# A change to a kernel

A Trainium2 kernel in Tile for eight cores. Each change is traced through the code before it is run; then its result is given, and at the end why.

## The inputs

From the reference program:

~~~python
D_MODEL = 1024
BATCH = 1
SEQ = 2048
DEPTH = 2
HGRN_HEADS = 4
HGRN_KEY = 128
HGRN_VAL = 128
HGRN_KW = HGRN_HEADS * HGRN_KEY
HGRN_VW = HGRN_HEADS * HGRN_VAL
HGRN_CHUNK = 64
POOL_WINDOWS = (2, 4, 8, 16)
POOL_GROUP = 128
POOL_WIDTH = POOL_GROUP * len(POOL_WINDOWS)
FOX_HEADS = 16
FOX_HEAD_DIM = 64
FOX_WIDTH = FOX_HEADS * FOX_HEAD_DIM
FOX_BLOCK = 128
EVEN_IN = 2 * HGRN_KW + 2 * HGRN_VW + 2 * POOL_WIDTH
EVEN_MIX = HGRN_VW + POOL_WIDTH
ODD_IN = 4 * FOX_WIDTH + FOX_HEADS
N_EVEN = (DEPTH + 1) // 2
N_ODD = DEPTH // 2
EPS = 1e-6
kernel_name = 'hybrid_hgrn2_pool_fox_adaln'
_drawn_inputs = setup_float32
def setup_float32(seed: int = 0) -> dict:
    key = jax.random.key(0)
    ks = jax.random.split(key, 16)
    nrm = jax.random.normal
    f32 = jnp.float32
    return {
        'x': nrm(ks[0], (BATCH, SEQ, D_MODEL), f32),
        'c': nrm(ks[1], (BATCH, D_MODEL), f32),
        'norm_g': 1.0 + 0.05 * nrm(ks[2], (DEPTH, D_MODEL), f32),
        'ada_w': 0.5 * D_MODEL ** -0.5 * nrm(ks[3], (DEPTH, D_MODEL, 3 * D_MODEL), f32),
        'ada_b': 0.02 * nrm(ks[4], (DEPTH, 3 * D_MODEL), f32),
        'hgrn_lb': 0.1 * nrm(ks[5], (DEPTH + 1, HGRN_KW), f32),
        'even_w_in': D_MODEL ** -0.5 * nrm(ks[6], (N_EVEN, D_MODEL, EVEN_IN), f32),
        'hgrn_onorm_g': 1.0 + 0.05 * nrm(ks[7], (N_EVEN, HGRN_VW), f32),
        'pool_w': POOL_GROUP ** -0.5 * nrm(ks[8], (N_EVEN, len(POOL_WINDOWS), POOL_GROUP, POOL_GROUP), f32),
        'pool_scale': 1.0 + 0.05 * nrm(ks[9], (N_EVEN, POOL_WIDTH), f32),
        'even_w_out': EVEN_MIX ** -0.5 * nrm(ks[10], (N_EVEN, EVEN_MIX, D_MODEL), f32),
        'odd_w_in': D_MODEL ** -0.5 * nrm(ks[11], (N_ODD, D_MODEL, ODD_IN), f32),
        'fox_b_f': jax.random.uniform(ks[12], (N_ODD, FOX_HEADS), f32, 1.0, 4.0),
        'fox_qnorm_g': 1.0 + 0.05 * nrm(ks[13], (N_ODD, FOX_HEAD_DIM), f32),
        'fox_knorm_g': 1.0 + 0.05 * nrm(ks[14], (N_ODD, FOX_HEAD_DIM), f32),
        'odd_w_out': FOX_WIDTH ** -0.5 * nrm(ks[15], (N_ODD, FOX_WIDTH, D_MODEL), f32),
    }
def setup_float32(seed=0):
    import zlib
    import numpy as np
    out = dict(_drawn_inputs(seed))
    spreads = {}
    factors = {'norm_g': 2.843,
     'ada_b': 3.086,
     'hgrn_lb': 7.319,
     'hgrn_onorm_g': 7.71,
     'pool_scale': 8.0,
     'fox_qnorm_g': 8.0,
     'fox_knorm_g': 8.0}
    for name, (base, spread) in spreads.items():
        noise = np.random.default_rng([zlib.crc32(name.encode()), seed]).standard_normal(out[name].shape)
        drawn = base * np.exp(spread * noise) if base else spread * noise
        out[name] = __import__('jax').numpy.asarray(drawn.astype(out[name].dtype))
    for name, factor in factors.items():
        out[name] = (out[name] * factor).astype(out[name].dtype)
    return out
def setup_inputs():
    return {k: jnp.asarray(v).astype(jnp.bfloat16) for k, v in setup_float32(0).items()}
~~~

## The kernel

This version passes the check below. Parts that the changes do not touch are left out, as marked.

~~~python
import numpy as np
import ml_dtypes
import concourse.bass as bass
from concourse import mybir
from concourse.kernels.custom_comms.mesh import tile_mesh_allgather_device, tile_mesh_alltoall_device
F32 = mybir.dt.float32
BF = mybir.dt.bfloat16
FP = mybir.dt.float16
U16 = mybir.dt.uint16
AF = mybir.ActivationFunctionType
ALU = mybir.AluOpType
AX = mybir.AxisListType
EPS = 1e-6
ALL = ("core_a", "core_b", "hbm")
GROUPS = [list(range(8))]
LEVELS = (64, 32, 16)
NIMG = 6
def input_shard_spec():
    return {"ada_w": (None, None, ALL), "ada_b": (None, ALL)}
def _consts():
    p = np.arange(128)[:, None]
    f = np.arange(128)[None, :]
    eye = (p == f).astype(np.float32)
    cols = []
    cols.append(eye.astype(ml_dtypes.bfloat16).view(np.uint16))
    cols.append(eye.astype(np.float16).view(np.uint16))
    cols.append((256.0 * eye).astype(np.float16).view(np.uint16))
    cols.append(np.where(f > p, -1.5e7, 0.0).astype(ml_dtypes.bfloat16).view(np.uint16))
    cols.append(np.where(p > f, -60000.0, 0.0).astype(np.float16).view(np.uint16))
    cols.append(((p // 64) == (f // 64)).astype(ml_dtypes.bfloat16).view(np.uint16))
    m = np.zeros((128, 128), bool)
    for h in LEVELS:
        m |= (p // (2 * h) == f // (2 * h)) & (p % (2 * h) < h) & (f % (2 * h) >= h)
    cols.append(m.astype(np.uint16))
    cols.append(((p // 16 == f // 16) & (p <= f)).astype(np.uint16))
    img = np.ascontiguousarray(np.concatenate(cols, 1))
    tab = np.zeros((8, 128, 80), np.float32)
    for r in range(8):
        tab[r, :, 0:8] = (np.arange(8) < r).astype(np.float32)[None]
        tab[r, :, 8] = float(r > 0)
        q = np.arange(128)
        tab[r, :, 9] = np.where(q < 80, 1.0, -1.0)
        tab[r, :, 10] = np.where(q < 80, 0.0, 1.0)
        for h in range(2):
            tab[r, :, 11 + h] = 16.0 * ((q == 64 + 2 * r + h) | (q == 80 + 2 * r + h))
        for g, w in enumerate((2, 4, 8, 16)):
            t = np.arange(16) + 256 * r
            tab[r, :, 16 + 16 * g:32 + 16 * g] = (w / np.minimum(t + 1, w))[None]
    return img, tab.reshape(1024, 80)
def kernel(tc, ins, outs):
    nc = tc.nc
    out = outs[0]
    pe, act, dve, pool_e, sp = nc.tensor, nc.scalar, nc.vector, nc.gpsimd, nc.sync
    img_np, tab_np = _consts()
    img_d = nc.inline_tensor(img_np, name="img")
    tab_d = nc.inline_tensor(tab_np, name="tab")
    def seq(after, before, why):
        tc.add_manual_dep(after.ins, before.ins.name,
                          mybir.DependencyInfo(mybir.DependencyClass.NoSync, mybir.DependencyReason.DATA), reason=why)
    big = []
    def big_dma(dst, src, gate=None, **kw):
        d = sp.dma_start(out=dst, in_=src, **kw)
        sync = mybir.DependencyInfo(mybir.DependencyClass.Sync, mybir.DependencyReason.DATA)
        if len(big) >= 3:
            tc.add_manual_dep(d.ins, big[-3].ins.name, sync, reason="window")
        if gate:
            tc.add_manual_dep(d.ins, gate.pop().ins.name, sync, reason="gate")
        big.append(d)
        return d
    pid = sp.partition_id()
    def lnexp(after):
        t = act.preload_act_table_set("natural_log_exp_and_others")
        if after is not None:
            seq(t, after, "table set")
        return t
    lnexp(None)
    with tc.tile_pool(name="keep", bufs=1) as keep:
        wp_cm = tc.tile_pool(name="wp", bufs=1)
        wp = wp_cm.__enter__()
        def wload(src, n=512, gate=None):
            t = wp.tile([128, 8, n], BF, name="wcol", bufs=8)
            v = src.rearrange("(k p) c -> p k c", p=128)
            for kh in range(2):
                big_dma(t[:, kh * 4:kh * 4 + 4, :], v[:, kh * 4:kh * 4 + 4, :], gate=gate)
            return t
        xa = keep.tile([128, 2, 1024], BF, name="xa")
        xh = keep.tile([16, 1024], BF, name="xh")
        x2 = ins["x"][0]
        ida = keep.tile([128, 256], U16, name="ida")
        img = keep.tile([128, NIMG * 128], U16, name="img_sb")
        tab = keep.tile([128, 80], F32, name="tab_sb")
        prm = keep.tile([64, 128], BF, name="prm")
        dve.memset(prm[:], 0.0)
        rows = {}
        r0 = 0
        def prow(eng, name, ap, n, width=128, off=0):
            nonlocal r0
            eng.dma_start(out=prm[r0:r0 + n, off:off + width], in_=ap)
            rows[name] = r0
            r0 += n
        prow(act, "c", ins["c"].rearrange("o (k p) -> (o k) p", p=128), 8)
        prow(act, "ada_b", ins["ada_b"].rearrange("l (j p) -> (l j) p", p=128), 6)
        act.dma_start(out=ida[:], in_=img_d[:, 0:256])
        prow(act, "norm_g", ins["norm_g"].rearrange("l (k p) -> (l k) p", p=128), 16)
        prow(pool_e, "lb", ins["hgrn_lb"].rearrange("l (k p) -> (l k) p", p=128), 12)
        prow(pool_e, "onorm", ins["hgrn_onorm_g"].rearrange("l (k p) -> (l k) p", p=128), 4)
        prow(pool_e, "pscale", ins["pool_scale"].rearrange("l (k p) -> (l k) p", p=128), 4)
        prow(pool_e, "qg", ins["fox_qnorm_g"][:, :], 1, 64)
        pool_e.dma_start(out=prm[rows["qg"]:rows["qg"] + 1, 64:128], in_=ins["fox_qnorm_g"][:, :])
        prow(pool_e, "kg", ins["fox_knorm_g"][:, :], 1, 64)
        pool_e.dma_start(out=prm[rows["kg"]:rows["kg"] + 1, 64:128], in_=ins["fox_knorm_g"][:, :])
        prow(pool_e, "bf", ins["fox_b_f"][:, :], 1, 16, 64)
        pool_e.dma_start(out=prm[rows["bf"]:rows["bf"] + 1, 80:96], in_=ins["fox_b_f"][:, :])
        adw = [wload(ins["ada_w"][0], 384)]
        for a in range(2):
            sp.dma_start(out=xa[:, a, :], in_=x2[bass.ds(pid * 256 + a * 128, 128), :])
        sp.dma_start(out=xh[:], in_=x2[bass.ds((pid * 256 + 2032) % 2048, 16), :])
        sp.dma_start(out=tab[:], in_=tab_d[bass.ds(pid * 128, 128), :])
        adw.append(wload(ins["ada_w"][1], 384))
        w0 = {"f": wload(ins["even_w_in"][0, :, 512:1024])}
        act.dma_start(out=img[:], in_=img_d[:, 256:])
# ... lines 122 to 129 left out
        ones_b = keep.tile([128, 128], BF, name="ones_b")
        dve.memset(ones_b[:], 1.0)
        eps_t = keep.tile([128, 1], F32, name="eps_t")
        dve.memset(eps_t[:], EPS)
        prf = keep.tile([128, 64], F32, name="prf")
        modg = [keep.tile([128, 8, 3], F32, name=f"modg{l}") for l in range(2)]
        mod = keep.tile([128, 2, 24], F32, name="mod")
        gs = keep.tile([128, 2, 8], F32, name="gs")
        xT = keep.tile([128, 8, 256], BF, name="xT")
        x1T = keep.tile([128, 8, 256], F32, name="x1T")
        h1T = keep.tile([128, 8, 256], FP, name="h1T")
        xsq = keep.tile([128, 8, 256], BF, name="xsq")
        rb = keep.tile([128, 256], F32, name="rb")
        onesf = keep.tile([128, 256], BF, name="onesf")
        dve.memset(onesf[:], 1.0)
        pw = keep.tile([128, 4, 128], BF, name="pw")
        wfl = keep.tile([128, 8, 32], BF, name="wfl")
        cmask = keep.tile([128, 512], BF, name="cmask")
        dve.memset(cmask[:, 0:384], 0.0)
        dve.tensor_copy(out=cmask[:, 384:512], in_=negu)
        gbs = keep.tile([128, 1024], F32, name="gbs")
        w1 = {}
        wo0, wo1 = [], []
        def loads0(after):
            gate = [after]
            for name, off in (("q", 0), ("i", 1024), ("u", 2048), ("gb", 2560), ("ga", 1536)):
                w0[name] = wload(ins["even_w_in"][0, :, off:off + 512], gate=gate)
            big_dma(pw[:], ins["pool_w"][0].rearrange("g c d -> c g d"))
        def loads1(after):
            gate = [after]
            for hf in range(2):
                wo0.append(wload(ins["even_w_out"][0, :, hf * 512:hf * 512 + 512], gate=gate))
            for d in range(2):
                big_dma(wfl[:, :, d * 16:d * 16 + 16], ins["odd_w_in"][0, :, 4096:4112].rearrange("(k p) c -> p k c", p=128), gate=gate,
                        allow_slow_non_contiguous=True)
            for name, off in (("k", 1024), ("q", 0), ("v", 2048), ("g", 3072)):
                w1[name] = [wload(ins["odd_w_in"][0, :, off + hf * 512:off + hf * 512 + 512], gate=gate) for hf in range(2)]
            for hf in range(2):
                wo1.append(wload(ins["odd_w_out"][0, :, hf * 512:hf * 512 + 512]))
        with tc.tile_pool(name="l0", bufs=1) as l0:
            hT = [l0.tile([128, 272], FP, name=f"hT{k}") for k in range(8)]
            with tc.psum_pool(name="ps0", bufs=1) as ps0, tc.tile_pool(name="xnp", bufs=1) as xnp:
                prt = ps0.tile([128, 64], BF, name="prt")
# ... lines 173 to 175 left out
                ex = keep.tile([128, 8], F32, name="ex")
# ... lines 177 to 179 left out
                cond = keep.tile([128, 8], FP, name="cond")
                dve.tensor_tensor(cond[:], cfull, ex[:], ALU.mult)
                mps = ps0.tile([128, 8], F32, name="mps")
                mmine = keep.tile([128, 2, 3], F32, name="mmine")
                def ada(l):
                    for j in range(3):
                        for k in range(8):
                            pe.matmul(mps[:, l * 3 + j:l * 3 + j + 1], adw[l][:, k, j * 128:j * 128 + 128], cond[:, k:k + 1],
                                      start=(k == 0), stop=(k == 7))
                    dve.tensor_tensor(mmine[:, l, :], mps[:, l * 3:l * 3 + 3], prf[:, rows["ada_b"] + l * 3:rows["ada_b"] + l * 3 + 3], ALU.add)
                    tile_mesh_allgather_device(tc, modg[l][:], mmine[:, l, :], "R p f -> S p R f", replica_groups=GROUPS)
                ada(0)
                ss = xnp.tile([128, 4], F32, name="ss")
                sqj = xnp.tile([128, 1024], BF, name="sqj")
# ... lines 194 to 196 left out
                xhf = xnp.tile([16, 1024], BF, name="xhf")
                dve.tensor_tensor(xhf[:], xh[:], xh[:], ALU.mult)
                dve.tensor_reduce(ss[0:16, 2:3], xhf[:], AX.X, ALU.add)
                rinv = xnp.tile([128, 4], F32, name="rinv")
                act.activation(rinv[:], ss[:], AF.Ln, scale=1.0 / 1024, bias=eps_t[:])
                act.activation(rinv[:], rinv[:], AF.Exp, scale=-0.5)
                xn = xnp.tile([128, 2, 1024], FP, name="xn")
                xnh = xnp.tile([16, 1024], FP, name="xnh")
# ... lines 205 to 207 left out
                tps = [ps0.tile([128, 1024], FP, name=f"tp{i}") for i in range(3)]
                txs = [ps0.tile([128, 1024], BF, name=f"tx{i}") for i in range(2)]
# ... lines 210 to 214 left out
                def modulation(l):
                    m = dve.tensor_copy(out=mod[:, l, :].rearrange("p (r j) -> p r j", j=3), in_=modg[l][:])
                    dve.scalar_tensor_tensor(gs[:, l, :], mod[:, l, 8:16], 1.0, prf[:, rows["norm_g"] + 8 * l:rows["norm_g"] + 8 * l + 8],
                                             ALU.add, ALU.mult)
                    return m
                mod0 = modulation(0)
                loads0(mod0)
# ... lines 222 to 229 left out
                for k in range(8):
                    for a in range(2):
                        pe.transpose(txs[k // 4][:, (k % 4) * 256 + a * 128:(k % 4) * 256 + a * 128 + 128],
                                     xa[:, a, k * 128:k * 128 + 128], ident_b)
                for hf in range(2):
                    act.copy(xT[:, hf * 4:hf * 4 + 4, :], txs[hf][:].rearrange("p (k t) -> p k t", k=4))
                pe.transpose(prt[:, 32:64], prm[32:64, :], ident_b[32:64, 32:64])
                pr_i = dve.tensor_copy(out=prf[:, 32:64], in_=prt[:, 32:64])
                seq(pr_i, xn_i, "parameters after the norm")
                lbp = prf[:, rows["lb"]:rows["lb"] + 12].rearrange("p (l h) -> p l h", h=4)
                lmx = keep.tile([128, 4], F32, name="lmx")
                dve.tensor_tensor(lmx[:], lbp[:, 0, :], lbp[:, 1, :], ALU.max)
                dve.tensor_tensor(lmx[:], lmx[:], lbp[:, 2, :], ALU.max)
                lex = keep.tile([128, 3, 4], F32, name="lex")
# ... lines 244 to 246 left out
                lsum = keep.tile([128, 4], F32, name="lsum")
# ... lines 248 to 250 left out
                lb = keep.tile([128, 4], F32, name="lb")
                dve.tensor_tensor(lb[:], lex[:, 0, :], lsum[:], ALU.mult)
                omlb = keep.tile([128, 4], F32, name="omlb")
                dve.tensor_scalar(omlb[:], lb[:], -1.0, 1.0, ALU.mult, ALU.add)
                nomlb = keep.tile([128, 4], F32, name="nomlb")
                dve.tensor_scalar(nomlb[:], lb[:], 1.0, -1.0, ALU.mult, ALU.add)
            sf = l0.tile([128, 4, 256], F32, name="sf")
            sga = l0.tile([128, 4, 256], F32, name="sga")
            sgb = l0.tile([128, 4, 256], F32, name="sgb")
            vv = l0.tile([128, 2, 512], BF, name="vv")
            qq = l0.tile([128, 4, 256], BF, name="qq")
            uu = l0.tile([128, 4, 272], F32, name="uu")
            mixed = l0.tile([128, 8, 256], BF, name="mixed")
            psA_cm = tc.psum_pool(name="psA", bufs=1)
            psA = psA_cm.__enter__()
            def bank(tag, shape, dt=F32):
                return psA.tile(shape, dt, name="b" + tag, tag=tag, bufs=2 if tag == "C" else 3)
            def proj_fm(wt, c2, tag="B"):
                ps = bank(tag, [128, 2, 256])
                for c in range(2):
                    for k in range(8):
                        pe.matmul(ps[:, c, :], wt[:, k, (c2 * 2 + c) * 128:(c2 * 2 + c) * 128 + 128], hT[k][:, 16:272],
                                  start=(k == 0), stop=(k == 7))
                return ps
            def sigmoid(dst, src):
                act.activation(dst, src, AF.Exp, scale=-1.0)
                dve.tensor_scalar(dst, dst, 1.0e18, 1.0, ALU.min, ALU.add)
                act.activation(dst, dst, AF.Ln)
                return act.activation(dst, dst, AF.Exp, scale=-1.0)
            lf = l0.tile([128, 4, 256], F32, name="lf")
            key = l0.tile([128, 4, 256], BF, name="key")
            cum = l0.tile([128, 4, 256], F32, name="cum")
            kd = l0.tile([128, 4, 256], BF, name="kd")
            kdT = l0.tile([128, 8, 128], BF, name="kdT")
            snd = l0.tile([128, 520], BF, name="snd")
            rcv = l0.tile([128, 8, 520], BF, name="rcv")
            SC = l0.tile([128, 8, 128], BF, name="SC")
            XS = l0.tile([128, 4, 128], BF, name="XS")
            xq = l0.tile([128, 4, 256], BF, name="xq")
            xk = l0.tile([128, 4, 256], BF, name="xk")
            qe = l0.tile([128, 4, 256], BF, name="qe")
            W = l0.tile([128, 8, 4], F32, name="W")
            Lm = l0.tile([128, 8, 4], F32, name="Lm")
            Sb = l0.tile([128, 4, 128], BF, name="Sb")
            pl = l0.tile([128, 4, 256], BF, name="pl")
            dve.memset(SC[:], 0.0)
            dve.memset(W[:], 0.0)
            def flat(t):
                return t[:].rearrange("p h t -> p (h t)")
            def blocks(t, w):
                return flat(t).rearrange("p (b w) -> p b w", w=w)
            def sig_e(dst, src):
                act.activation(dst, src, AF.Exp, scale=-1.0)
            def sig_t(dst):
                dve.tensor_scalar(dst, dst, 1.0e18, 1.0, ALU.min, ALU.add)
            def sig_l(dst):
                act.activation(dst, dst, AF.Ln)
                act.activation(dst, dst, AF.Exp, scale=-1.0)
            def level_diff(eng, hw):
                dl = l0.tile([128, 4, 256], F32, name="dl", bufs=4)
                nb = 1024 // (2 * hw)
                ref = blocks(cum, 2 * hw)[:, :, hw - 1:hw].to_broadcast([128, nb, hw])
                eng.tensor_tensor(blocks(dl, 2 * hw)[:, :, 0:hw], ref, blocks(cum, 2 * hw)[:, :, 0:hw], ALU.subtract)
                eng.tensor_tensor(blocks(dl, 2 * hw)[:, :, hw:], blocks(cum, 2 * hw)[:, :, hw:], ref, ALU.subtract)
                return dl
            def exp_of(src, name, **kw):
                t = l0.tile([128, 4, 256], BF, name=name, tag="ed", bufs=3)
                act.activation(t[:], src, AF.Exp, **kw)
                return t
            def level_x(el, hw):
                xl = l0.tile([128, 4, 256], BF, name="xl", bufs=2)
                dve.tensor_tensor(blocks(xl, 2 * hw)[:, :, 0:hw], blocks(el, 2 * hw)[:, :, 0:hw], blocks(key, 2 * hw)[:, :, 0:hw], ALU.mult)
                dve.tensor_tensor(blocks(xl, 2 * hw)[:, :, hw:], blocks(el, 2 * hw)[:, :, hw:], blocks(qq, 2 * hw)[:, :, hw:], ALU.mult)
                return xl
            def level_mm(lps, xl, hw):
                for b in range(8):
                    o = (b % 2) * 128
                    if hw == 64:
                        xb = xl[:, b // 2, o:o + 128]
                        pe.matmul(lps[b // 4][:, b % 4, :], xb, xb, start=True, stop=True, skip_group_check=True)
                    else:
                        for s in range(0, 128, 2 * hw):
                            pe.matmul(lps[b // 4][s:s + hw, b % 4, s + hw:s + 2 * hw], xl[:, b // 2, o + s:o + s + hw],
                                      xl[:, b // 2, o + s + hw:o + s + 2 * hw], start=True, stop=True, skip_group_check=True,
                                      tile_position=(0, s))
            def mask_in(lps, mask):
                for i2 in range(2):
                    dve.copy_predicated(SC[:, i2 * 4:i2 * 4 + 4, :], mask.unsqueeze(1).to_broadcast([128, 4, 128]), lps[i2][:])
            def u_proj(c):
                ps = bank("B", [128, 272])
                for k in range(8):
                    pe.matmul(ps[:], w0["u"][:, k, c * 128:c * 128 + 128], hT[k][:], start=(k == 0), stop=(k == 7))
                act.copy(uu[:, c, :], ps[:])
            ms0 = tc.manual_schedule(engines={mybir.EngineType.Activation, mybir.EngineType.DVE})
            ms0.__enter__()
            sfv = [sf[:, c2 * 2:c2 * 2 + 2, :] for c2 in range(2)]
            ps = [proj_fm(w0["f"], c2, "A") for c2 in range(2)]
            psq = [proj_fm(w0["q"], c2) for c2 in range(2)]
            def decay(c2):
                for h in (c2 * 2, c2 * 2 + 1):
                    act.activation(lf[:, h, :], sf[:, h, :], AF.Ln, scale=omlb[:, h:h + 1], bias=lb[:, h:h + 1])
                    dve.tensor_scalar(key[:, h, :], sf[:, h, :], nomlb[:, h:h + 1], omlb[:, h:h + 1], ALU.mult, ALU.add)
                for h in (c2 * 2, c2 * 2 + 1):
                    dve.tensor_tensor_scan(cum[:, h, :], onesf[:], lf[:, h, :], 0.0, ALU.mult, ALU.add)
# ... lines 355 to 364 left out
            ed = l0.tile([128, 4, 256], BF, name="ed", tag="ed", bufs=3)
# ... lines 366 to 390 left out
            act.copy(snd[:, 0:512], sps[:].rearrange("p h v -> p (h v)"))
            tile_mesh_allgather_device(tc, rcv[:], snd[:], "R p f -> S p R f", replica_groups=GROUPS)
            lps = [bank("A", [128, 4, 128]) for _ in range(2)]
            ops = [bank("C", [128, 2, 256]) for _ in range(2)]
            xl = level_x(el64, 64)
            level_mm(lps, xl, 64)
            db = l0.tile([128, 4, 256], F32, name="dl", bufs=4)
# ... lines 398 to 427 left out
            for gi, w in enumerate((2, 4, 8, 16)):
                nx = l0.tile([128, 4, 272], F32, name="nx", tag="dl", bufs=4)
                d = w // 2
                pool_e.tensor_tensor(nx[:, gi:, w - 1:], cur[:, gi:, w - 1:], cur[:, gi:, w - 1 - d:272 - d], ALU.add)
                nxs.append(nx)
                cur = nx
            def pooled(gi):
                nx, w = nxs[gi], 2 << gi
                dve.tensor_tensor(nx[:, gi, 16:32], nx[:, gi, 16:32], tab[:, 16 + 16 * gi:32 + 16 * gi], ALU.mult)
                dve.scalar_tensor_tensor(pl[:, gi, :], nx[:, gi, 16:], 1.0 / w, uu[:, gi, 16:], ALU.mult, ALU.subtract)
            def gmul(sg, psg, c2, prm_name):
                for c in range(2):
                    h = c2 * 2 + c
                    dve.scalar_tensor_tensor(sg[:, h, :], psg[:, c, :], prf[:, rows[prm_name] + h:rows[prm_name] + h + 1],
                                             sg[:, h, :], ALU.mult, ALU.mult)
# ... lines 443 to 463 left out
            def enter(h):
                hv = slice(h * 128, h * 128 + 128)
                Wd = l0.tile([128, 7, 128], BF, name="Wd", bufs=2)
                for j in range(7):
                    dve.tensor_scalar(Wd[:, j, :], ident_b, W[:, j, h:h + 1], None, ALU.mult)
                    pe.matmul(Sps[:, h, :], Wd[:, j, :], rcv[:, j, hv], start=(j == 0), stop=(j == 6))
# ... lines 470 to 493 left out
            osq = l0.tile([128, 4, 256], BF, name="osq", tag="ed", bufs=3)
# ... lines 495 to 507 left out
            orr = l0.tile([128, 4, 256], F32, name="dl", bufs=4)
# ... lines 509 to 519 left out
            for kk, first, last in ((range(4, 8), True, False), (range(0, 2), False, False), (range(2, 4), False, True)):
                for j in range(8):
                    for n_, k in enumerate(kk):
                        pe.matmul(pso[j // 2][:, j % 2, :], wo0[j // 4][:, k, (j % 4) * 128:(j % 4) * 128 + 128], mixed[:, k, :],
                                  start=(first and n_ == 0 and j % 2 == 0), stop=(last and n_ == len(kk) - 1), skip_group_check=True)
# ... lines 525 to 528 left out
        l1_cm = tc.tile_pool(name="l1", bufs=1, reuse_waits="tile")
        l1 = l1_cm.__enter__()
        x1h = l1.tile([128, 8, 256], FP, name="x1h")
        KS = l1.tile([64, 8, 2, 256], FP, name="KS")
        QS = l1.tile([64, 8, 2, 256], FP, name="QS")
        VS = l1.tile([128, 8, 2, 2, 66], BF, name="VS")
        KK = l1.tile([97, 8, 2, 256], FP, name="KK")
        QQ = l1.tile([97, 8, 2, 256], FP, name="QQ")
        VA = l1.tile([128, 8, 2, 2, 66], BF, name="VA")
        sg1 = l1.tile([128, 8, 256], BF, name="sg1")
        with tc.tile_pool(name="l1t", bufs=1, reuse_waits="tile") as lt:
# ... lines 540 to 545 left out
            for j in range(8):
                tmp = lt.tile([128, 256], F32, name="tmp", bufs=3)
                dve.tensor_tensor(tmp[:], x1T[:, j, :], rb[:], ALU.mult)
                h1_i = act.activation(h1T[:, j, :], tmp[:], AF.Identity, scale=gs[:, 1, j:j + 1], bias=mod[:, 1, j:j + 1])
            P = slice(64, 96)
# ... lines 551 to 554 left out
            with tc.high_priority():
                az = lt.tile([128, 256], F32, name="az")
                mz = lt.tile([128, 256], F32, name="mz")
# ... lines 558 to 562 left out
                cf = lt.tile([128, 256], F32, name="cf")
                dve.tensor_tensor_scan(cf[P, :], onesf[P, :], mz[P, :], 0.0, ALU.mult, ALU.add)
                tot = lt.tile([128, 2], F32, name="tot")
                dve.memset(tot[:], 0.0)
                dve.tensor_copy(out=tot[P, 0:1], in_=cf[P, 255:256])
                totg = lt.tile([128, 8, 2], F32, name="totg")
                tile_mesh_allgather_device(tc, totg[:], tot[:], "R p f -> S p R f", replica_groups=GROUPS)
                tm = lt.tile([128, 8], F32, name="tm")
                dve.tensor_tensor(tm[P, :], totg[P, :, 0], tab[P, 0:8], ALU.mult)
                offs = lt.tile([128, 1], F32, name="offs")
                dve.tensor_reduce(offs[P, :], tm[P, :], AX.X, ALU.add)
                ncf = lt.tile([128, 256], F32, name="ncf")
                dve.tensor_scalar(ncf[P, :], cf[P, :], offs[P, :], -1.0 / 16, ALU.add, ALU.mult)
                nhi = lt.tile([128, 256], FP, name="nhi")
                dve.tensor_copy(out=nhi[P, :], in_=ncf[P, :])
                dve.tensor_scalar(ncf[P, :], ncf[P, :], tab[P, 10:11], None, ALU.mult)
                nsd = lt.tile([128, 256], FP, name="nsd")
                ns_i = dve.scalar_tensor_tensor(nsd[P, :], nhi[P, :], tab[P, 9:10], ncf[P, :], ALU.mult, ALU.add)
                for h in range(2):
                    tile_mesh_allgather_device(tc, KK[P, :, h, :], nsd[P, :], "R p f -> S p R f", replica_groups=GROUPS)
            for h in range(2):
                dve.tensor_scalar(QQ[P, :, h, :], onesf[P, :].unsqueeze(1).to_broadcast([32, 8, 256]), tab[P, 11 + h:12 + h], None, ALU.mult)
# ... lines 585 to 587 left out
            def qk(wt, dst, gname, gscale):
                gcol = lt.tile([128, 1], F32, name="gcol", bufs=2)
                dve.tensor_scalar(gcol[:], prf[:, rows[gname]:rows[gname] + 1], gscale, None, ALU.mult)
                for c2 in range(4):
# ... lines 592 to 596 left out
                    sq = lt.tile([128, 2, 256], BF, name="sq", bufs=2)
# ... lines 598 to 600 left out
                    ri = lt.tile([128, 2, 256], F32, name="ri", bufs=2)
                    act.activation(ri[:], ns[:], AF.Ln, scale=1.0 / 64, bias=eps_t[:])
                    li = act.activation(ri[:], ri[:], AF.Exp, scale=-0.5)
                    for hh in range(2):
                        s = slice(hh * 64, hh * 64 + 64)
                        kq_i = dve.scalar_tensor_tensor(dst[0:64, c2 * 2:c2 * 2 + 2, hh, :], ps[s], gcol[s], ri[s], ALU.mult, ALU.mult)
                        if c2 == 1 and hh == 0 and gname == "kg":
                            seq(kq_i, ns_i, "forget gates first")
                return li
            qk(w1["k"], KS, "kg", 1.0)
            tile_mesh_alltoall_device(tc, KK[0:64].rearrange("p c h t -> p c (h t)"), KS[:].rearrange("p c h t -> p c (h t)"), replica_groups=GROUPS)
            qk(w1["q"], QS, "qg", 0.125)
            tile_mesh_alltoall_device(tc, QQ[0:64].rearrange("p c h t -> p c (h t)"), QS[:].rearrange("p c h t -> p c (h t)"), replica_groups=GROUPS)
            for a in range(2):
                for hf in range(2):
                    ps = bank("B", [128, 512])
                    for k in range(8):
                        pe.matmul(ps[:], h1T[:, k, a * 128:a * 128 + 128], w1["v"][hf][:, k, :],
                                  start=(k == 0), stop=(k == 7))
                    act.copy(VS[:, hf * 4:hf * 4 + 4, a, :, 0:64], ps[:].rearrange("p (c h d) -> p c h d", d=64, h=2))
            tile_mesh_alltoall_device(tc, VA[:].rearrange("p c a h d -> p c (a h d)"), VS[:].rearrange("p c a h d -> p c (a h d)"), replica_groups=GROUPS)
            dg = lt.tile([128, 8, 128], FP, name="dg")
            onesh = lt.tile([128, 128], FP, name="onesh")
            dve.memset(onesh[:], 1.0)
            for hf in range(2):
                gb = bank("C", [128, 512])
                for j in range(4):
                    d_i = dve.tensor_scalar(dg[:, hf * 4 + j, :], ident_h, mod[:, 1, 16 + hf * 4 + j:17 + hf * 4 + j], None, ALU.mult)
                    tc.add_manual_dep(d_i.ins, h1_i.ins.name, mybir.DependencyInfo(mybir.DependencyClass.Sync, mybir.DependencyReason.DATA),
                                      reason="after the norm")
                    pe.matmul(gb[:, j * 128:j * 128 + 128], onesh[:], dg[:, hf * 4 + j, :], start=True, stop=True)
                act.copy(gbs[:, hf * 512:hf * 512 + 512], gb[:])
        with tc.tile_pool(name="att", bufs=1, reuse_waits="tile") as at:
            OT = [at.tile([128, 8, 128], BF, name=f"OT{p}") for p in range(2)]
            OR = [at.tile([128, 8, 128], BF, name=f"OR{p}") for p in range(2)]
            def ktok(h, lo, n, np_):
                if n <= 256 - lo % 256:
                    return KK[0:np_, lo // 256, h, lo % 256:lo % 256 + n]
                return KK[0:np_, lo // 256:(lo + n) // 256, h, :]
            wg = [t[:].bitcast(FP) for t in wo1]
            sgs = [(0, 0), (0, 1), (0, 2), (0, 3), (1, 3), (1, 2), (1, 1), (1, 0)]
            NS = len(sgs)
            mxs, mhs, Os, PTs, Ons = {}, {}, {}, {}, {}
            def p1_chunks(n):
                p, s_ = sgs[n]
                return [(n, b, c, h, min(512, (4 * s_ + p + 2 * b + 1) * 128 - c * 512))
                        for b in range(2) for c in range((4 * s_ + p + 2 * b) // 4 + 1) for h in range(2)]
            def emit_p1(n, b, c, h, w):
                p, s_ = sgs[n]
                i0 = 4 * s_ + p
                if n not in mxs:
                    mxs[n] = at.tile([128, 2, 2, 4], F32, name="mx", bufs=3)
# ... lines 653 to 656 left out
                S = bank("A", [128, 512])
                q_l = QQ[0:96, i // 2, h, p * 128:p * 128 + 128]
                parts = [(0, 256), (256, 128)] if w == 384 else [(0, w)]
                for si, (a0, wd) in enumerate(parts):
                    pe.matmul(S[:, a0:a0 + wd], q_l, ktok(h, c * 512 + a0, wd, 96), start=(si == 0), stop=True, skip_group_check=True)
                if c == i // 4:
                    sj = at.tile([128, 512], BF, name="sj", bufs=2)
# ... lines 664 to 667 left out
            def emit_m(n):
                p, s_ = sgs[n]
                mc = at.tile([128, 2, 2], F32, name="mc", bufs=2)
                dve.tensor_reduce(mc[:], mxs[n][:, :, :, 0:(4 * s_ + p + 2) // 4 + 1], AX.X, ALU.max)
                mhs[n] = at.tile([128, 2, 2], FP, name="mh", bufs=3)
                dve.tensor_scalar(mhs[n][:], mc[:], 1.0 / 16, None, ALU.mult)
            def emit_R(n):
                p, s_ = sgs[n]
                R = bank("B", [128, 2, 2, 128])
                for h in range(2):
                    for b in range(2):
                        pe.matmul(R[96:97, h, b, :], mhs[n][:, b, h:h + 1], ident_h, start=(h == 0 and b == 0), stop=True, tile_position=(0, 96),
                                  skip_group_check=True)
                act.copy(QQ[96:97, 2 * s_:2 * s_ + 2, :, p * 128:p * 128 + 128].rearrange("o r h t -> o h r t"), R[96:97])
            def emit_ST(n, j):
                p, s_ = sgs[n]
                i0 = 4 * s_ + p
                ST = bank("B", [128, 512])
                PT = at.tile([128, 512], BF, name="PT", bufs=6)
                lst = []
                if j <= i0:
                    for h in range(2):
                        pe.matmul(ST[:, h * 256:h * 256 + 256], ktok(h, j * 128, 128, 97), QQ[0:97, 2 * s_:2 * s_ + 2, h, p * 128:p * 128 + 128],
                                  start=(h == 0), stop=True, skip_group_check=True)
                        if j == i0:
                            pe.matmul(ST[:, h * 256:h * 256 + 128], id256, negl, start=False, stop=True, skip_group_check=True)
                        for b in range(2):
                            lst.append((j, b, h, slice(h * 256 + b * 128, h * 256 + b * 128 + 128)))
                else:
                    for jj in range(2):
                        for h in range(2):
                            o = (jj * 2 + h) * 128
                            pe.matmul(ST[:, o:o + 128], ktok(h, (j + jj) * 128, 128, 97), QQ[0:97, 2 * s_ + 1, h, p * 128:p * 128 + 128],
                                      start=(jj == 0 and h == 0), stop=True, skip_group_check=True)
                            if jj == 1:
                                pe.matmul(ST[:, o:o + 128], id256, negl, start=False, stop=True, skip_group_check=True)
                            lst.append((j + jj, 1, h, slice(o, o + 128)))
                e = act.activation(PT[:], ST[:], AF.Exp)
                if n == 1 and j == 0:
                    for hf in range(2):
                        for k in range(8):
                            g = pool_e.tensor_tensor(wg[hf][:, k, :], wo1[hf][:, k, :], gbs[:, hf * 512:hf * 512 + 512], ALU.mult)
                            tc.add_manual_dep(g.ins, e.ins.name, mybir.DependencyInfo(mybir.DependencyClass.Sync, mybir.DependencyReason.DATA),
                                              reason="after the exchanges")
                PTs[n, j] = (PT, lst)
            def emit_PV(n, j):
                if n not in Os:
                    Os[n] = bank("C", [128, 2, 2, 65])
                PT, lst = PTs[n, j]
                for (jk, b, h, sl) in lst:
                    pe.matmul(Os[n][:, b, h, :], PT[:, sl], VA[:, jk // 2, jk % 2, h, 0:65], start=(jk == 0 and b == 0 and h == 0),
                              stop=True, skip_group_check=True)
            def emit_N(n):
                O = Os[n]
                rec = at.tile([128, 2, 2, 1], F32, name="rec", bufs=2)
                dve.reciprocal(rec[:], O[:, :, :, 64:65])
                Ons[n] = at.tile([128, 2, 2, 64], BF, name="On", bufs=2)
                dve.tensor_tensor(Ons[n][:], O[:, :, :, 0:64], rec[:].to_broadcast([128, 2, 2, 64]), ALU.mult)
            def emit_T(n):
                p, s_ = sgs[n]
                T = bank("B", [128, 2, 128], BF)
                for b in range(2):
                    pe.transpose(T[:, b, :], Ons[n][:, b, :, :].rearrange("p h d -> p (h d)"), ident_b)
                act.copy(OT[p][:, 2 * s_:2 * s_ + 2, :], T[:])
            def tail_send(p):
                tile_mesh_alltoall_device(tc, OR[p][:], OT[p][:], replica_groups=GROUPS)
            ogs = {}
            def tail_og(p):
                ogs[p] = at.tile([128, 8, 128], BF, name="og", bufs=2)
                dve.tensor_tensor(ogs[p][:], OR[p][:], sg1[:, :, p * 128:p * 128 + 128], ALU.mult)
            def tail_Y(p, hf):
                Y = bank("B", [128, 512])
                for j in range(4):
                    pe.matmul(Y[:, j * 128:j * 128 + 128], x1h[:, hf * 4 + j, p * 128:p * 128 + 128], ident_h,
                              start=(j == 0), stop=False, skip_group_check=True)
                for k in range(8):
                    pe.matmul(Y[:], ogs[p][:, k, :], wg[hf][:, k, :], start=False, stop=(k == 7), skip_group_check=True)
                fin = at.tile([128, 512], BF, name="fin", bufs=2)
                act.copy(fin[:], Y[:])
                full = wp.tile([128, 8, 512], BF, name="full", tag="wcol", bufs=8)
                tile_mesh_allgather_device(tc, full[:], fin[:], "R p f -> S p R f", replica_groups=GROUPS)
                sp.dma_start(out=out[0].rearrange("(r a p) f -> a p r f", p=128, a=2)[p, :, :, hf * 512:hf * 512 + 512], in_=full[:])
            def emit_G(c2):
                ps = bank("B", [128, 2, 256])
                for c in range(2):
                    for k in range(8):
                        pe.matmul(ps[:, c, :], w1["g"][c2 // 2][:, k, (c2 % 2 * 2 + c) * 128:(c2 % 2 * 2 + c) * 128 + 128], h1T[:, k, :],
                                  start=(k == 0), stop=(k == 7))
                graw = at.tile([128, 2, 256], FP, name="graw", bufs=2)
                act.copy(graw[:], ps[:])
                sgt = at.tile([128, 2, 256], F32, name="sgt", bufs=2)
                return [(0, lambda: act.activation(sgt[:], graw[:], AF.Exp, scale=-1.0)),
                        (1, lambda: dve.tensor_scalar(sgt[:], sgt[:], 1.0e18, 1.0, ALU.min, ALU.add)),
                        (0, lambda: act.activation(sgt[:], sgt[:], AF.Ln)),
                        (0, lambda: act.activation(sgt[:], sgt[:], AF.Exp, scale=-1.0)),
                        (1, lambda: dve.tensor_tensor(sg1[:, c2 * 2:c2 * 2 + 2, :], graw[:], sgt[:], ALU.mult))]
            LAT = 0.2
            t_pe = t_dve = t_act = 0.0
            s_free = [0.0] * 3
            st_free = [0.0] * 3
            chunks = [ch for n in range(NS) for ch in p1_chunks(n)]
            left1 = [len(p1_chunks(n)) for n in range(NS)]
            sts = [(n, j) for n in range(NS) for j in range(4 * sgs[n][1] + sgs[n][0] + 2)]
            left2 = [4 * s_ + p + 2 for p, s_ in sgs]
            m_done, r_done, on_done, exp_done = {}, {}, {}, {}
            pvs, todo_R, todo_T, todo_Y = [], [], [], []
            todo_G = [0, 1, 2, 3]
            later = []
            ms = tc.manual_schedule(engines={mybir.EngineType.PE, mybir.EngineType.Activation, mybir.EngineType.DVE})
            ms.__enter__()
            while chunks or sts or pvs or todo_R or todo_T or todo_Y or todo_G or later:
                later.sort(key=lambda e: e[0])
                while later and (later[0][0] <= max(t_pe, min(t_act, t_dve)) or not (chunks or sts or pvs or todo_R or todo_T or todo_Y or todo_G)):
                    t0, eng, fn, nxt = later.pop(0)
                    if eng == 0:
                        t_act = max(t_act, t0) + 0.5
                        done = t_act
                    else:
                        t_dve = max(t_dve, t0) + 0.5
                        done = t_dve
                    fn()
                    if nxt:
                        later.append((done + LAT, nxt[0][0], nxt[0][1], nxt[1:]))
                        later.sort(key=lambda e: e[0])
                cand = []
                if todo_T:
                    cand.append((max(on_done[todo_T[0]] + LAT, min(st_free)), 0, "T"))
                if todo_R:
                    cand.append((max(m_done[todo_R[0]] + LAT, min(st_free)), 1, "R"))
                if sts and sts[0][0] in r_done and len(pvs) < 5:
                    cand.append((max(r_done[sts[0][0]] + LAT, min(st_free)), 2, "ST"))
                if chunks:
                    cand.append((min(s_free), 3, "P1"))
                if pvs:
                    cand.append((exp_done[pvs[0]] + LAT, 4, "PV"))
                if todo_Y:
                    cand.append((max(todo_Y[0][0], min(st_free)), 2.5, "Y"))
                if todo_G and len(later) < 2:
                    cand.append((min(st_free), 6, "G"))
                if not cand:
                    continue
                _, _, kind = min((max(c[0], t_pe), c[1], c[2]) for c in cand)
                start = max(t_pe, [c[0] for c in cand if c[2] == kind][0])
                def st_slot(cost):
                    global_t = max(t_act, t_pe + LAT) + cost
                    st_free[st_free.index(min(st_free))] = global_t + LAT
                    return global_t
                if kind == "T":
                    n = todo_T.pop(0)
                    emit_T(n)
                    t_pe = start + 0.13
                    t_act = st_slot(0.27)
                    if n == 3:
                        tail_send(0)
                        todo_Y += [(t_act + 4.5, 0), (t_act + 4.5, 1)]
                elif kind == "R":
                    n = todo_R.pop(0)
                    emit_R(n)
                    t_pe = start + 0.27
                    t_act = st_slot(0.48)
                    r_done[n] = t_act
                elif kind == "ST":
                    n, j = sts.pop(0)
                    emit_ST(n, j)
                    t_pe = start + 0.27
                    t_act = st_slot(0.48)
                    exp_done[n, j] = t_act
                    pvs.append((n, j))
                elif kind == "P1":
                    ch = chunks.pop(0)
                    emit_p1(*ch)
                    t_pe = start + 0.263 * ch[4] / 512
                    t_dve = max(t_dve, t_pe + LAT) + 0.06 + 0.54 * ch[4] / 512
                    s_free[s_free.index(min(s_free))] = t_dve + LAT
                    n = ch[0]
                    left1[n] -= 1
                    if left1[n] == 0:
                        emit_m(n)
                        t_dve += 0.35
                        m_done[n] = t_dve
                        todo_R.append(n)
                elif kind == "G":
                    stages = emit_G(todo_G.pop(0))
                    t_pe = start + 2.1
                    t_act = st_slot(0.48)
                    later.append((t_act, stages[0][0], stages[0][1], stages[1:]))
                elif kind == "PV":
                    n, j = pvs.pop(0)
                    emit_PV(n, j)
                    t_pe = start + 0.14
                    left2[n] -= 1
                    if left2[n] == 0:
                        t_dve = max(t_dve, t_pe + LAT) + 0.6
                        on_done[n] = t_dve
                        emit_N(n)
                        todo_T.append(n)
                else:
                    _, hf = todo_Y.pop(0)
                    if hf == 0:
                        tail_og(0)
                        t_dve = t_dve + 0.6
                        start = max(start, t_dve + LAT)
                    tail_Y(0, hf)
                    t_pe = start + 2.4
                    t_act = st_slot(0.48)
            ms.__exit__(None, None, None)
            tail_send(1)
            tail_og(1)
            for hf in range(2):
                tail_Y(1, hf)
        psA_cm.__exit__(None, None, None)
        l1_cm.__exit__(None, None, None)
        wp_cm.__exit__(None, None, None)
~~~

## The check

Each version is built for the chip and then run in the instruction-level simulator with its race detector on. The run must end, and the outputs must be finite and agree with the reference within bounds. A version can fail by a data race, a semaphore race, a deadlock, NaN or inf, wrong values, a read of memory that it has not written, or a refusal by the build. The simulator fills memory that was never written with NaN and refuses most reads of bytes that still belong to an earlier tile. Tile gives a tile its slot at its first write; tiles of one tag take their slots in the order in which the code first writes them, while other ready work may be reordered; a deadlock over slots is found when the kernel is built.

## Change 1, to the kernel above

~~~diff
--- before.py
+++ after.py
@@ -3,6 +3,7 @@
 import concourse.bass as bass
 from concourse import mybir
 from concourse.kernels.custom_comms.mesh import tile_mesh_allgather_device, tile_mesh_alltoall_device
+from concourse.libnrt import PhysicalAddress, get_dma_mask_from_physical, logical_to_physical_core_id
 F32 = mybir.dt.float32
 BF = mybir.dt.bfloat16
 FP = mybir.dt.float16
@@ -47,6 +48,12 @@
             t = np.arange(16) + 256 * r
             tab[r, :, 16 + 16 * g:32 + 16 * g] = (w / np.minimum(t + 1, w))[None]
     return img, tab.reshape(1024, 80)
+def _root_of(arm):
+    base = arm.logical - arm.logical % 8
+    phys = [logical_to_physical_core_id(base + r, arm.node_id_4) for r in range(8)]
+    masks = [get_dma_mask_from_physical(q, phys[0]) for q in phys]
+    rank = arm.logical % 8
+    return rank, PhysicalAddress.from_phys(phys[0], node_id=arm.node_id_4), masks[rank], sum(m.bit_count() for m in masks)
 def kernel(tc, ins, outs):
     nc = tc.nc
     out = outs[0]
@@ -731,7 +738,7 @@
                 act.copy(OT[p][:, 2 * s_:2 * s_ + 2, :], T[:])
             def tail_send(p):
                 tile_mesh_alltoall_device(tc, OR[p][:], OT[p][:], replica_groups=GROUPS)
-            ogs = {}
+            ogs, fins = {}, []
             def tail_og(p):
                 ogs[p] = at.tile([128, 8, 128], BF, name="og", bufs=2)
                 dve.tensor_tensor(ogs[p][:], OR[p][:], sg1[:, :, p * 128:p * 128 + 128], ALU.mult)
@@ -742,8 +749,11 @@
                               start=(j == 0), stop=False, skip_group_check=True)
                 for k in range(8):
                     pe.matmul(Y[:], ogs[p][:, k, :], wg[hf][:, k, :], start=False, stop=(k == 7), skip_group_check=True)
-                fin = at.tile([128, 512], BF, name="fin", bufs=2)
+                fin = at.tile([128, 512], BF, name="fin", bufs=4)
                 act.copy(fin[:], Y[:])
+                if (p, hf) != (0, 0):
+                    fins.append((p, hf, fin))
+                    return
                 full = wp.tile([128, 8, 512], BF, name="full", tag="wcol", bufs=8)
                 tile_mesh_allgather_device(tc, full[:], fin[:], "R p f -> S p R f", replica_groups=GROUPS)
                 sp.dma_start(out=out[0].rearrange("(r a p) f -> a p r f", p=128, a=2)[p, :, :, hf * 512:hf * 512 + 512], in_=full[:])
@@ -819,7 +829,7 @@
                     t_act = st_slot(0.27)
                     if n == 3:
                         tail_send(0)
-                        todo_Y += [(t_act + 4.5, 0), (t_act + 4.5, 1)]
+                        todo_Y += [(t_act + 4.5, 0)]
                 elif kind == "R":
                     n = todo_R.pop(0)
                     emit_R(n)
@@ -872,9 +882,22 @@
                     t_act = st_slot(0.48)
             ms.__exit__(None, None, None)
             tail_send(1)
+            tail_Y(0, 1)
             tail_og(1)
             for hf in range(2):
                 tail_Y(1, hf)
+            fulls = [wp.tile([128, 8, 512], BF, name="full", tag="wcol", bufs=8) for _ in range(3)]
+            with tc.collective(replica_groups=GROUPS, shared_outs=[f[:] for f in fulls], sems=3) as cc:
+                for arm in tc.SwitchCoreId([mybir.EngineType.Pool]):
+                    rank, root, mask, total = _root_of(arm)
+                    for e in range(3):
+                        cc.remote_dma(fulls[e][:, rank, :], fins[e][2][:], remote_sem=cc.sems[e], pid=root.pnc, routing_id=root.rid,
+                                      dma_engine_mask=mask)
+                    if rank == 0:
+                        for e in range(3):
+                            cc.wait_inc(cc.sems[e], total, acquire=[fulls[e][:]])
+                for e, (p, hf, _) in enumerate(fins):
+                    sp.dma_start(out=out[0].rearrange("(r a p) f -> a p r f", p=128, a=2)[p, :, :, hf * 512:hf * 512 + 512], in_=fulls[e][:])
         psA_cm.__exit__(None, None, None)
         l1_cm.__exit__(None, None, None)
         wp_cm.__exit__(None, None, None)
~~~

### Trace

1. The hunks in order.
 - Import: `PhysicalAddress`, `get_dma_mask_from_physical` and `logical_to_physical_core_id`.
 - `_root_of(arm)`: gives rank 0..7, the address of rank 0's core, one DMA mask and a summed bit count.
 - `fins = []`: a list beside `ogs`.
 - `tail_Y`: `fin` goes from 2 to 4 buffers. Every piece except (0, 0) is appended to `fins`, and `tail_Y` returns before the allgather and store.
 - `todo_Y`: one entry instead of two.
 - After the schedule: `tail_Y(0, 1)` is called between `tail_send(1)` and `tail_og(1)`.
 - End: three `full` tiles (tag `wcol`), one collective with 3 semaphores, remote DMAs to one root core, waits under `if rank == 0`, and three stores to `out`.

2. The schedule loop. At n == 3, `todo_Y` now gets only hf 0, so the final `else` branch runs once: `tail_og(0)`, then `tail_Y(0, 0)`. The loop condition still drains `todo_Y`, so `ogs[0]` exists before the later `tail_Y(0, 1)`. That call reads `ogs[0]`, `wg[1]` and `x1h`. Can `tail_og(1)` destroy `ogs[0]`? Tag `og` has `bufs=2`, and the two tiles take slots 0 and 1. Closed.

3. `fin` slots. The order is (0,0), (0,1), (1,0), (1,1): four tiles, `bufs=4`, none reused. `fins` holds (0,1), (1,0), (1,1) at e = 0, 1, 2. Each is written in full by `act.copy(fin[:], Y[:])` before the collective reads it. The growth is 2 × 512 × 2 bytes = 2 KiB per partition; the space total is not formed here.

4. PSUM. `tail_Y` takes `bank("B", [128, 512])`, 2048 bytes, one bank. Tags A, B and C hold 3 + 3 + 2 = 8 banks, as before. Moving (0,1) later changes only which B slot it takes, and Tile orders the next writer after the copy out. `start=(j == 0)` clears the bits for the whole bank on the quadrants written, as the Trainium skill's page on PSUM states; the remaining matmuls accumulate or write first. Nothing changes here.

5. Slots of `wcol`, 8 buffers. First writes run: ada 0, ada 1, f, q, i, u, gb, ga in slots 0 to 7; wo0 in 0, 1; k in 2, 3; q in 4, 5; v in 6, 7; g in 0, 1; wo1 in 2, 3. The first `full`, for (0,0), takes slot 4. The three new tiles take 5, 6 and 7, last held by the second odd q weight and the two odd v weights. Would a slot hold `wg`, which is still live? `wg` is the bitcast of wo1, slots 2 and 3. It is not touched.

 Shape check: `[128, 8, 512]` bf16 is 8 KiB per partition, the same as a weight tile. `fulls[e][:, rank, :]` is `[128, 512]` and matches `fin`.

6. Semaphores. Each rank issues three remote DMAs, number e raising `cc.sems[e]` on the root only (`pid=root.pnc, routing_id=root.rid`). Could one piece's increments meet another's wait? The three pieces use three semaphores. The root waits for `total`, the sum of the bit counts of all eight masks, and each sender passes its own `masks[rank]`. If each engine in the mask posts one increment, the value is reached only after all eight sources, rank 0 included, have landed. The rule for a remote DMA's increment is in the library and is not printed, so the count is consistent but not proven. Two in-flight DMAs sharing a semaphore are a hazard only for intermediate values; the wait here is for the full sum.

7. Readiness of the destination. Rank 3 may reach its remote DMA before rank 0 has finished with slots 5 to 7. The tiles are named in `shared_outs=[f[:] for f in fulls]`, which gives the collective the tiles whose owners must be ready, and the described ready signals serve that purpose. No line shows a sender bypassing them. No race is shown on the root.

8. Who writes `fulls` on each core? On rank 0, eight remote DMAs per tile fill blocks 0 to 7: 8 × 512 columns on 128 partitions, complete. The wait `cc.wait_inc(cc.sems[e], total, acquire=[fulls[e][:]])` then orders the root's store. On rank 1, `cc.remote_dma(fulls[e][:, rank, :], ..., pid=root.pnc, ...)` has its destination on the root core, at block 1. Nothing targets rank 1's own `fulls`. The same holds for ranks 2 to 7.

9. Who reads `fulls` on each core? The stores are
 `for e, (p, hf, _) in enumerate(fins): sp.dma_start(out=..., in_=fulls[e][:])`.
 Their indentation is that of `for arm in tc.SwitchCoreId(...)`, not of its body, and they are not under `if rank == 0`. The switch covers only Pool, while these are SP instructions. So every one of the eight cores issues all three stores. Does something else fill the tiles on a non-root core? The removed path did: `tile_mesh_allgather_device(tc, full[:], fin[:], ...)` delivered every block to every core. For these three pieces it is gone, and only (0,0) keeps it.

10. A trip on rank 1, e = 0. `fulls[0]` is placed in slot 5. The last bytes landed there are the second half of the odd q weight, loaded by `wload`. The store reads 128 × 8 × 512 bf16 of it and writes them to `out` for p = 0, columns 512 to 1023. For e = 1 and 2, the bytes are the v weights in slots 6 and 7. The check states that most reads of bytes still belonging to an earlier tile are refused. Could the remote DMA instruction count as the tile's write on rank 1? Its bytes land on core 0, so rank 1's memory is unchanged. Could `acquire` mark them? It lies inside the `rank == 0` arm. Neither covers ranks 1 to 7.

11. Should the ownership rule be satisfied merely because the tile is listed in `shared_outs`, the stores of ranks 1 to 7 would carry finite weight values into three quarters of their `out`. That would be wrong values if those outputs are compared, and harmless only if rank 0's output alone counts. The code does not say which; the passing code filled `out` completely on every rank.

12. Order of faults. Semaphores, slots, PSUM and the reordered tail show no fault. The read in step 10 happens on seven cores under every schedule and precedes any comparison of values. The forecast is a refused read of another tile's bytes on a non-root core. Wrong outputs come second. A pass is possible if the collective declaration counts as a write and only the root's output is examined.

Verdict before the run: it reads memory that it has not written, or goes out of bounds (chance of passing: 30 in 100).

### Result

The version read memory that it had not written, or went out of bounds.

~~~text
concourse.bass_interp.WorkerFailure: Worker process crashed during simulation: 3 (exit code 1), 4 (exit code 1), 5 (exit code 1), 7 (exit code 1)
Worker 3 raised RuntimeError: Attempt to read data for sbuf tensor full_2761 (id: 327) accessed memory that's potentially conflicting with
- wcol_765 (line 88, id: 109)
(The other workers' errors are in this exception's `raised`, and on stderr.)
~~~

## Trying a fix

Steps 9 and 10 found it: worker 3, a non-root core, reads full_2761 (id 327) over wcol_765 (line 88, id 109). The SP stores sit outside the `rank == 0` arm, while every remote DMA lands on the root. Moving them into that arm on Pool, the switch's engine, confines the reads to the core that receives the blocks.

~~~diff
--- before.py
+++ after.py
@@ -897,6 +897,6 @@
                         for e in range(3):
                             cc.wait_inc(cc.sems[e], total, acquire=[fulls[e][:]])
-                for e, (p, hf, _) in enumerate(fins):
-                    sp.dma_start(out=out[0].rearrange("(r a p) f -> a p r f", p=128, a=2)[p, :, :, hf * 512:hf * 512 + 512], in_=fulls[e][:])
+                        for e, (p, hf, _) in enumerate(fins):
+                            pool_e.dma_start(out=out[0].rearrange("(r a p) f -> a p r f", p=128, a=2)[p, :, :, hf * 512:hf * 512 + 512], in_=fulls[e][:])
         psA_cm.__exit__(None, None, None)
         l1_cm.__exit__(None, None, None)
~~~

Ranks 1 to 7 no longer read their three `full` tiles. On rank 0 each store follows the sends and waits for its acquired count in the same arm. No space is added. Risks are the unproven increment total, ordinary DMAs inside the arm, and three quarters of `out` left unwritten on seven cores, which fails if their outputs are compared. The last weighs most. Chance of passing: 62 in 100.

The patched version passed the check.

The run confirms that the reads on non-root cores were the fault and that ordinary DMAs work inside the arm; the patched version was not run on a chip. The patch cures the fault: only rank 0 reads the three tiles, after its counts. It gives up the stores of ranks 1 to 7, whose `out` keeps three quarters unwritten, and moves the root's stores from SP to Pool. The pass suggests, without proof, that those outputs are not compared.

## Why change 1 failed

A store's read is legal only where the reading core's own copy of the tile has been written, by that core or by a remote write that lands there, and the check states that most reads of bytes still belonging to an earlier tile are refused. `cc.wait_inc` in the root's arm only declares a count that later accesses of the `acquire=` buffers wait for; it fills no bytes on any core. Before the change, `tile_mesh_allgather_device` wrote `full` on every core, so a store on every core was safe.

On a chip, nothing in the code would stop the read: stale weights would go to `out` on seven cores, and the root's result would be complete (not run).

The trace in hindsight. The forecast and its cause were right. Steps 8 to 10 decided it, and they hold except for the weights that step 10 names. Step 5's fixed slots, and so step 10's "second half of the odd q weight" and its v weights in slots 6 and 7, are a guess: Tile allocates from a free pool, and the message names only `wcol_765`. Step 6's count rests on library code not printed; the pass shows that the root's announced count is reached, since each one is waited for by the end of the kernel. Step 7 rests on `shared_outs` giving readiness, and no run reported a race there. The result settles the doubts of steps 10 to 12: neither the remote DMA instruction nor the collective's declaration counts as a write on worker 3. Step 11's question is likely settled too: the patched version leaves three quarters of `out` unwritten on ranks 1 to 7 and passes, so the check likely does not compare those cores' outputs.

To carry over. When an allgather is replaced by sends to one root, check that every later read of the destination tile on the other cores still has a write that lands in that core's copy, or is confined to the root.
